# A change to a kernel

A Trainium2 kernel in Tile. Each change is traced through the code before it is run; then its result is given, and at the end why.

## The inputs

From the reference program:

~~~python
D_MODEL = 1024
BATCH = 1
SEQ = 128
DEPTH = 1
DEC_BATCH = 1
DEC_SEQ = 1024
PAST_LEN = 128
GRID_W = 64
MIX_WIDTH = D_MODEL
LRU_WIDTH = MIX_WIDTH // 2
LRU_BLOCKS = 8
LRU_BLOCK_W = LRU_WIDTH // LRU_BLOCKS
LRU_CONV_WIDTH = 4
LRU_CONV_PAD_LEFT = 2
LRU_C = 8.0
RET_WIDTH = MIX_WIDTH - LRU_WIDTH
RET_HEADS = 4
RET_HEAD_DIM = RET_WIDTH // RET_HEADS
RET_CHUNK = 128
IN_WIDTH = 2 * LRU_WIDTH + 4 * RET_WIDTH
FFN_HIDDEN = ((8 * D_MODEL // 3 + 127) // 128) * 128
FFN_CONV_WIDTH = 3
N_MOD = 6
EPS = 1e-6
kernel_name = 'hymba_rglru_retention_convffn_dit_step'
~~~

The reference program's inputs, by name, type and shape:

~~~text
x_prompt: float32 [1, 128, 1024]
x_sample: float32 [1, 1024, 1024]
state_lru_fw: float32 [1, 1, 512]
state_lru_bw: float32 [1, 1, 512]
state_ret_fw: float32 [1, 1, 4, 128, 128]
state_ret_bw: float32 [1, 1, 4, 128, 128]
c: float32 [1, 1024]
c_ctx: float32 [1024]
norm1_w: float32 [1, 1024]
w_mod: float32 [1, 1024, 6144]
b_mod: float32 [1, 6144]
w_in: float32 [1, 1024, 3072]
lru_conv_w: float32 [1, 4, 512]
lru_conv_b: float32 [1, 512]
lru_wa_fw: float32 [1, 8, 64, 64]
lru_ba_fw: float32 [1, 512]
lru_wx_fw: float32 [1, 8, 64, 64]
lru_bx_fw: float32 [1, 512]
lru_lambda_fw: float32 [1, 512]
lru_wa_bw: float32 [1, 8, 64, 64]
lru_ba_bw: float32 [1, 512]
lru_wx_bw: float32 [1, 8, 64, 64]
lru_bx_bw: float32 [1, 512]
lru_lambda_bw: float32 [1, 512]
ret_decay_fw: float32 [1, 4]
ret_decay_bw: float32 [1, 4]
ret_gn_w: float32 [1, 512]
w_out: float32 [1, 1024, 1024]
norm2_w: float32 [1, 1024]
ffn_w_gate: float32 [1, 1024, 2816]
ffn_w_up: float32 [1, 1024, 2816]
ffn_conv_w: float32 [1, 3, 3, 2816]
ffn_conv_b: float32 [1, 2816]
ffn_w_down: float32 [1, 2816, 1024]
final_norm_w: float32 [1024]
~~~

## The kernel

This version passes the check below. Parts that the changes do not touch are left out, as marked.

~~~python
import numpy as np
import concourse.bass as bass
import concourse.tile as tile
from concourse import mybir
F32 = mybir.dt.float32
F32R = mybir.dt.float32r
BF16 = mybir.dt.bfloat16
AF = mybir.ActivationFunctionType
ALU = mybir.AluOpType
MUL, ADD, SUB = ALU.mult, ALU.add, ALU.subtract
D = 1024
T = 1152
NB = 3
BW = 384
NT = 9
KD = 8
LW = 512
FH = 2816
NF = 22
# ... lines 20 to 26 stand in the diff
SEQ = ('c1 m0 p0 x0 h0 m1 x1 h1 m2 x2 w1 c0 m3 x3 m4 x4 w2 m5 x5 l0 m6 x6 w3 p1 m7 x7 | '
       'y0 s0 t1 y1 s1 t2 l1 y2 s2 t3 y3 s3 t4 y4 s4 t5 y5 s5 t6 y6 s6 t7 y7 s7 t8 t0')
WARM, NU, CD = 4, 14, 1
PIN0 = True
PIN1 = False
PINH = True
PINS = False
G0 = 0
ND = (0, 6)
CPIN = ()
M0 = 9
FB = (6, 0, 1)
EXTRA = ((4, 'l', 0), (20, 'g', 0))
PA, PB = (), ()
PINL = True
PRE = (10, 300, 100)
PM = [(m, k) for m in (1, 2, 3) for k in range(0, 8, 2)]
TORD = (1, 2, 3, 0, 4, 5, 6, 7, 8)
ORDER = ("R0 L0 R0 L0 R0 L0 R0 R0 R1 L1 L0 R1 R0 L1 L1 R1 R1 R1 R1 L2 "
         "R2 L1 R2 L2 R2 R3 L2 R2 R2 R2 R3 L3 R3 R3 L3 R3 L3 R3 L2 L3")
FIRST = (0, 12, 16, 8)
class Rot:
    def __init__(self, views):
        self.v, self.i = views, -1
    def __call__(self):
        self.i += 1
        return self.v[self.i % len(self.v)]
def body(tc, I, O):
    nc = tc.nc
    V, S, G, PE, Q = nc.vector, nc.scalar, nc.gpsimd, nc.tensor, nc.sync
    from contextlib import ExitStack
    ctx = ExitStack()
    with ctx:
        cp_ = ctx.enter_context(tc.tile_pool(name="cst", bufs=1))
        wp = ctx.enter_context(tc.tile_pool(name="wp", bufs=1))
        hp = ctx.enter_context(tc.tile_pool(name="hp", bufs=16))
        pp = ctx.enter_context(tc.tile_pool(name="pp", bufs=1, space=bass.MemoryType.PSUM))
        dp = ctx.enter_context(tc.tile_pool(name="dp", bufs=1, space=bass.MemoryType.DRAM))
        ps = pp.tile([128, 8, 512], F32, name="ps")
        ysc = dp.tile([NT, KD, 128, 128], F32, name="ysc")
        x2sc = dp.tile([NT, 128, D], F32, name="x2sc")
        rvec = dp.tile([2, 4, 128], F32, name="rvec")
        tvec = dp.tile([4, 256], F32, name="tvec")
        mrow = dp.tile([2, 2, D], F32, name="mrow")
        hsc = dp.tile([6, 128, D], F32, name="hsc")
        asc = dp.tile([NF, 128, T], F32, name="asc")
# ... lines 73 to 80 left out
        def wr():
            return wp.tile([128, 1024], F32, name="wr", tag="wr", bufs=4)
        def wh():
            return wp.tile([128, 1024], F32R, name="wh", tag="wh", bufs=3)
        def wl():
            return wp.tile([128, 1024], F32R, name="wl", tag="wl", bufs=3)
        def wg():
            return wp.tile([128, 1024], F32, name="wg", tag="g", bufs=2)
        def wt():
            return wp.tile([128, 1024], F32, name="wt", tag="wt", bufs=2)
        def ht_(n=U, dt=F32R, name="h", h0=0):
            return hp.tile([128, HW], dt, name=name, tag="h")[:, h0:h0 + n]
        pj = tc.tile_pool(name="pj", bufs=1)
        pq = pj.__enter__()
        def u_(name, n=U, dt=F32):
            return pq.tile([128, n], dt, name=name, tag="u", bufs=NU)
        def t_(name, n, bufs):
            return pq.tile([128, n], F32, name=name, tag=name, bufs=bufs)
        Ac1, Bc1, rcol, ecol, negsp, halfsp, mc = (
            t_(n, w, 1) for n, w in (("Ac1", 16), ("Bc1", 16), ("rcol", 28), ("ecol", 28), ("negsp", 8), ("halfsp", 8), ("mc", 64)))
        def pc(o, n=1):
            return par[:, o:o + n]
        hh = [ht_(U + 2, name="hh", h0=HW - U - 2) for _ in range(KD)]
        hl = [ht_(U + 2, name="hl", h0=HW - U - 2) for _ in range(KD)]
# ... lines 105 to 109 left out
        sbk = Rot([6, 7])
        def mm(out, l, r, start, stop):
            PE.matmul(out, l, r, start=start, stop=stop, skip_group_check=True)
        after, last_load = None, [None]
        def prep(src, n=1024, new=None):
            with tc.high_priority(offset=PREP):
                raw, h, l = (a()[:, :n] for a in new or (wr, wh, wl))
                with tc.issue_after(after) if after else ExitStack():
                    last_load[0] = Q.dma_start(raw, src)
                S.activation(h, raw, AF.Copy)
                G.tensor_tensor(l, raw, h.bitcast(F32), SUB)
            return h, l
        def cols(b, shift):
            return slice(b * BW, (b + 1) * BW) if not shift else slice(0 if b == 0 else 2 + b * BW, 2 + (b + 1) * BW)
        def gemm_T(b0, w, xh, xl, shift=False):
            h, l = (a.rearrange("p (k m) -> p k m", m=128) for a in w)
            nk = len(xh)
# ... lines 127 to 146 left out
        def y_load(k):
            xb[k] = t_(*YT[k])
            with order():
                return Q.dma_start(xb[k], I["xt"][k, :, :BW])
# ... lines 151 to 158 left out
        def tok_load(t):
            raw = wg()
# ... lines 161 to 173 left out
        for _ in range(WARM):
# ... lines 175 to 178 left out
        PREP = 0
# ... lines 180 to 194 left out
        def wl_load(i):
            raw = wr()
# ... lines 197 to 212 left out
        def decays():
            sm = t_("sf", 128, 1)
            lamdec = pc(P_LAM, 16)
            na, y, s, s2, p = (sm[:, 16 * i:16 * i + 16] for i in range(1, 6))
# ... lines 217 to 238 left out
        def mod_dot(dst, k, raw, rows, junk, pin=False, cs=(1, 0), pool=()):
# ... lines 240 to 253 left out
        def scale(k, c, pin=False):
# ... lines 255 to 257 left out
        def shift(k):
            mod_dot(Bc1, k, msh[k], crow, mj(), pool=(0,) if k in PB else ())
            sh, bm = cond(Bc1, k), pc(P_BM + 8 + k)
            S.activation(hh[k][:, 0:2], sh, AF.Identity, bias=bm)
            V.scalar_tensor_tensor(hl[k][:, 0:2], sh, bm, hh[k][:, 0:2].bitcast(F32), ADD, SUB)
        def modulate(k, c, src, lo, hi, pin=False):
# ... lines 264 to 269 left out
        def norm(blks, b):
            n = len(blks)
            t0, nt = 3 * blks[0], 3 * n
# ... lines 273 to 293 left out
        def m_finish(kind, c, dst, cs, pin=False):
# ... lines 295 to 303 left out
        def part(k, js, blks, bank, by_tile):
            prod = [(j, i, w, x) for j in js for i, (w, x) in enumerate(zip((0, 0, 1), (hh, hl, hh)))]
            prod = [p + (blk,) for p in (prod if by_tile else sorted(prod, key=lambda q: q[1])) for blk in blks]
# ... lines 307 to 319 left out
        for k in range(KD):
# ... lines 321 to 323 left out
            if k < KD - 1:
                wf_prep(k + 1)
            if k >= CD:
                scale(k - CD, 0, True)
            part(k, range(4), (1, 2), lambda j, blk: 2 * j + blk - 1, k == KD - 1)
        wx_prep(0)
        loads(seq[1])
        for k in range(KD - CD, KD):
            scale(k, 0)
        for j, kind in enumerate("xkvq"):
            early[FIRST[j]] = [u_(kind + "0") for _ in range(2 if kind == "x" else 1)]
        FK = tuple(zip(FIRST, "xkvq", (0,) * 4)) + EXTRA
        def raw_out(i, b):
            S.activation(early[i][-1][:, BW:].rearrange("p (b n) -> p b n", b=2), ps[:, b:b + 2, 2:BW + 2], AF.Copy)
        for j in range(4):
            raw_out(FIRST[j], 2 * j)
        for n, (i, kind, c) in enumerate(EXTRA):
            for k in range(KD):
# ... lines 342 to 351 left out
        for k in range(KD):
            part(k, range(6), (0,), lambda j, blk: B0[j], k == KD - 1)
# ... lines 354 to 356 left out
        def complete(j):
# ... lines 358 to 360 left out
            cs = m_const(i, kind, c, ps[:, b, 0:2])
            V.tensor_tensor(dst[-1][:, :BW], ps[:, b, 2:BW + 2], SS[:, :BW], MUL)
            V.tensor_tensor(dst[-1][:, BW:], dst[-1][:, BW:], SS[:, BW:], MUL)
            if i in FIRST:
                m_finish(kind, c, dst, cs)
            else:
                late[i] = (kind, c, dst, cs)
# ... lines 368 to 370 left out
        for _ in range(G0):
            gb()
        vec = t_("sf", 128, 1)[:, 0:16]
        V.tensor_scalar(vec[:, 0:4], rcol[:, 4:8], pc(P_DL), None, ADD)
# ... lines 375 to 377 left out
        b = sbk()
        PE.transpose(ps[0:16, b, 0:128], vec, ident)
        vrow = t_("so", 128, 1)
        V.tensor_copy(vrow[0:16, :], ps[0:16, b, 0:128])
        for i in range(2):
            Q.dma_start(tvec[:, i * 128:(i + 1) * 128], vrow[4 * i:4 * i + 4, :])
            Q.dma_start(rvec[i], vrow[8 + 4 * i:12 + 4 * i, :])
        def mtile(i, kind, c):
            if i in early:
                if i in late:
                    m_finish(*late[i], pin=PINL)
                return early[i]
            dst = [u_(kind) for _ in range(2 if kind == "x" else 1)]
            w = prep(I["win"][i])
            g = gb()
            gemm_T(g, w, hh, hl, True)
            cs = m_const(i, kind, c, ps[:, g, 0:2])
            V.tensor_tensor(b3(dst[-1]), ps[:, g:g + NB, 2:BW + 2], b3(SS), MUL)
            m_finish(kind, c, dst, cs)
            return dst
        def mod_bg(m, k, dst, rows, junk, raw, pin=False):
            with tc.issue_after(after) if after and m < 4 else ExitStack():
                Q.dma_start(raw, I["wm"][m, k])
            mod_dot(dst, k, raw, rows, junk, pin, pool=(0,) if (m, k) in PM else ())
        def mod_gate(g, grow):
# ... lines 403 to 409 stand in the diff
        todo = [(m, k) for m in (1, 2, 3) for k in range(KD)]
        def mod_step():
            if not todo:
                return
            m, k = todo.pop(0)
            with tc.high_priority(offset=PREP):
                mod_bg(m, k, (Bc2, Ac2, gcol)[m - 1], crow, mj(), wg(), True)
            if m == 1:
                V.tensor_scalar(cond(Bc2, k), cond(Bc2, k), pc(P_BM + 16 + k), None, ADD)
            elif m == 2:
                V.tensor_scalar(cond(Ac2, k), cond(Ac2, k), b1c[:, 8 + k:9 + k], pc(P_N2 + k), ADD, MUL)
        def lru(c):
            wgt = prep(I["wgate"][c], 512)
            xc, lx = mtile(c, "x", c)
            cw = [pc(P_CW + 4 * j + c) for j in range(4)]
            for j in (0, 1, 3):
                for lo, hi in ((0, 128), (128, T)):
                    s, e = (lo + 2 - j, hi) if j < 2 else (lo, hi - 1)
                    V.scalar_tensor_tensor(xc[:, s:e], lx[:, s + j - 2:e + j - 2], cw[j], xc[:, s:e], MUL, ADD)
            xh, xl = u_("xh", dt=F32R), u_("xl", dt=F32R)
            S.activation(xh, xc, AF.Copy)
            V.tensor_tensor(xl, xc, xh.bitcast(F32), SUB)
            yield
            gw = [a.rearrange("p (g m) -> p g m", m=128) for a in wgt]
            def gate(i, dst):
                g = gb()
                gemm_T(g, (gw[0][:, i, :], gw[1][:, i, :]), [xh], [xl])
                S.activation(b3(dst), psg(g), AF.Sigmoid, bias=pc(P_GB + 4 * i + c))
            bufs = []
            for d in range(2):
                bufs.append((u_("P"), u_("Q")))
                gate(2 * d, bufs[d][0])
                gate(2 * d + 1, bufs[d][1])
            yield
            for d in range(2):
                P, Qq = bufs[d]
                Tt = u_("T")
                ns, hs = negsp[:, 4 * d + c:4 * d + c + 1], halfsp[:, 4 * d + c:4 * d + c + 1]
                h0 = pc(P_H0 + 4 * d + c)
                S.activation(Tt, P, AF.Tanh, scale=hs)
                S.activation(P, P, AF.Exp, scale=ns)
                V.tensor_tensor(Qq, Qq, xc, MUL)
                V.scalar_tensor_tensor(Tt, P, 1.0, Tt, ADD, MUL)
                V.scalar_tensor_tensor(P, Tt, 2.0, Tt, SUB, MUL)
                S.activation(P, P, AF.Sqrt, scale=-1.0)
                V.tensor_scalar(Tt, Tt, -1.0, 1.0, MUL, ADD)
                V.tensor_tensor(Qq, Qq, P, MUL)
                if d == 0:
                    V.tensor_tensor_scan(P[:, 0:128], Tt[:, 0:128], Qq[:, 0:128], 0.0, MUL, ADD)
                    V.tensor_tensor_scan(P[:, 128:], Tt[:, 128:], Qq[:, 128:], h0, MUL, ADD)
                    V.tensor_copy(nlru[:, c:c + 1], P[:, 0:1])
                else:
                    V.tensor_tensor_scan(P[:, 0:128][:, ::-1], Tt[:, 0:128][:, ::-1], Qq[:, 0:128][:, ::-1],
                                         0.0, MUL, ADD)
                    V.tensor_tensor_scan(P[:, 128:][:, ::-1], Tt[:, 128:][:, ::-1], Qq[:, 128:][:, ::-1],
                                         h0, MUL, ADD)
                    V.tensor_copy(nlru[:, 4 + c:5 + c], P[:, 127:128])
            Pf, Pb = bufs[0][0], bufs[1][0]
            V.tensor_tensor(Pf, Pf, Pb, ADD)
# ... lines 469 to 471 left out
            Q.dma_start(ysc[:, 2 * c].rearrange("t p i -> p t i"), Pf.rearrange("p (t i) -> p t i", i=128))
            yield
        def ret(h):
# ... lines 475 to 479 left out
            msk = t_("msk", BW, 1)
            tv = tvec[h:h + 1, :]
            Q.dma_start(msk[:, 0:128], bass.AP(tensor=tv.tensor, offset=tv.offset, ap=[[1, 128], [1, 128]]))
            for i in range(2):
                Q.dma_start(msk[:, 128 * (i + 1):128 * (i + 2)], rvec[i, h:h + 1].to_broadcast([128, 128]))
# ... lines 485 to 533 left out
            for blk in range(3):
                b = sbk()
                for i in range(3):
                    t = 3 * blk + i
                    mm(ps[:, b, i * 128:(i + 1) * 128], tl(RK, t), tl(RQ, t), True, True)
                am, qf, qb = t_("am", BW, 1), t_("qf", BW, 1), t_("qb", BW, 1)
                r3 = lambda v: v.rearrange("p (c n) -> p c n", n=128)
                V.tensor_tensor(r3(am), r3(ps[:, b, 0:BW]), bc(mT[:, ::-1]), MUL)
                qs = RQ[:, blk * BW:(blk + 1) * BW]
                V.tensor_tensor(r3(qf), r3(qs), bc(hf), MUL)
                V.tensor_tensor(r3(qb), r3(qs), bc(hb), MUL)
                bo = sbk()
                for i in range(3):
                    t = 3 * blk + i
                    c = t - 1
                    o = ps[:, bo, i * 128:(i + 1) * 128]
                    mm(o, tl(am, i), tl(RVN, t), True, c < 0)
                    if c >= 0:
                        mm(o, tl(qb, i), SB[:, c], False, False)
                        mm(o, tl(qf, i), SF[:, c], False, True)
                on = t_("kb", BW, 2)
                bnst, bnag, gsc = t_("bnst", 18, 2), t_("bnag", 6, 2), t_("gsc", 8, 2)
                ag = bnag.rearrange("p (c n) -> p c n", n=2)
                for i in range(3):
                    st = bnst[:, 6 * i:6 * i + 6]
                    V.bn_stats(st, ps[:, bo, i * 128:(i + 1) * 128])
                    V.bn_aggr(bnag[:, 2 * i:2 * i + 2], st)
                var, rstd = gsc[:, 0:3], gsc[:, 3:6]
                V.tensor_scalar(var, ag[:, :, 1], EPS, None, ADD)
                G.tensor_tensor(rstd, var, mh[:, 0:3], ALU.pow)
                for i in range(3):
                    V.tensor_scalar(tl(on, i), ps[:, bo, i * 128:(i + 1) * 128], bnag[:, 2 * i:2 * i + 1],
                                    rstd[:, i:i + 1], SUB, MUL)
                b = sbk()
                for i in range(3):
                    PE.transpose(ps[:, b, i * 128:(i + 1) * 128], tl(on, i), ident)
                sl = slice(blk * BW, (blk + 1) * BW)
                V.scalar_tensor_tensor(RG[:, sl], ps[:, b, 0:BW], pc(P_GN + h), RG[:, sl], MUL, MUL)
                Q.dma_start(ysc[3 * blk:3 * blk + 3, 2 * h + 1].rearrange("t p i -> p t i"),
                            RG[:, sl].rearrange("p (t i) -> p t i", i=128))
            yield
        gens = {"LR"[i] + str(c): f(c) for c in range(4) for i, f in enumerate((lru, ret))}
        for i, g in enumerate(ORDER.split()):
            PREP = PRE[1] if i >= PRE[0] else PRE[2]
            next(gens[g])
# ... lines 579 to 581 left out
        Q.dma_start(O["nlru"], nlru)
        mod_gate(0, t_("so", 128, 1))
        g1 = [wg(), wg()]
        pj.__exit__(None, None, None)
        fpc = tc.tile_pool(name="fp", bufs=1)
        fp = fpc.__enter__()
        xb0 = [fp.tile([128, KD, BW], F32R, name="xb%d" % i) for i in range(2)]
        xq = {q: [fp.tile([128, 4, BW], F32R, name="x%s%d" % (q, i)) for i in range(2)] for q in ("11", "21", "22")}
        woh = [ht_(D, name="woh") for _ in range(KD)]
        wol = [ht_(D, name="wol") for _ in range(KD)]
        Y = {}
        def y_load(t, part):
            if part == 0:
                Y[t] = (wh(), wl())
            y, (h, l) = wr(), Y[t]
            sl = slice(0, 768) if part == 0 else slice(768, 1024)
            ks = slice(0, 6) if part == 0 else slice(6, 8)
            Q.dma_start(y[:, sl].rearrange("p (k i) -> p k i", i=128), ysc[t, ks].rearrange("k p i -> p k i"))
            S.activation(h[:, sl], y[:, sl], AF.Copy)
            V.tensor_tensor(l[:, sl], y[:, sl], h[:, sl].bitcast(F32), SUB)
        def wo_prep(k):
            raw = wr()
            Q.dma_start(raw, I["wout"][k])
            S.activation(woh[k], raw, AF.Copy)
            G.tensor_tensor(wol[k], raw, woh[k].bitcast(F32), SUB)
        def nat(pair, xh, xl, w_h, w_l, first, last, hs=(0, 1)):
            for h in hs:
                for i, (a, w) in enumerate(((xh, w_h), (xh, w_l), (xl, w_h))):
                    mm(ps[:, pair + h, :], a, w[:, h * 512:(h + 1) * 512], first and i == 0, last and i == 2)
        def y_mm(t, k, pair):
# ... lines 612 to 620 stand in the diff
                            g1[c].rearrange("p (h n) -> p h n", h=2), MUL)
            V.tensor_tensor(xv, xv, tm, ADD)
            Q.dma_start(x2sc[t], xv)
            ss, rs = stat[:, t:t + 1], stat[:, 16 + t:17 + t]
            S.activation(tm, xv, AF.Square, accum_out=ss)
            V.tensor_scalar(ss, ss, 1.0 / D, EPS, MUL, ADD)
            G.tensor_tensor(rs, ss, mh[:, 0:1], ALU.pow)
            V.tensor_scalar(tm, xv, rs, None, MUL)
            ht = fp.tile([128, KD, 128], F32, name="ht", tag="ht")
            for q in range(2):
                b = sbk()
                for i in range(4):
                    k = 4 * q + i
                    PE.transpose(ps[:, b, i * 128:(i + 1) * 128], tm[:, k * 128:(k + 1) * 128], ident)
                for i in range(4):
                    k = 4 * q + i
                    S.activation(ht[:, k], ps[:, b, i * 128:(i + 1) * 128], AF.Identity,
                                 bias=Bc2[:, 8 * c + k:8 * c + k + 1], scale=Ac2[:, 8 * c + k:8 * c + k + 1])
            sl = slice(t % 3 * 128, (t % 3 + 1) * 128)
            parts = {0: ((xb0, ht),), 1: ((xq["11"], ht[:, 0:4]), (xq["21"], ht[:, 4:8])), 2: ((xq["22"], ht[:, 4:8]),)}
# ... lines 641 to 649 stand in the diff
        for t in range(3):
            pairs[t] = pr()
            y_load(t, 0)
        for k in range(6):
            wo_prep(k)
            for t in range(3):
                y_mm(t, k, pairs[t])
        wo_prep(6)
        wo_prep(7)
        for t in range(3):
            y_load(t, 1)
            for k in (6, 7):
                y_mm(t, k, pairs[t])
# ... lines 663 to 834 stand in the diff
            part = stat[:, 30:32]
            xv = n_("xv", 3)
            Q.dma_start(xv, x2sc[t])
            dst = O["yp"] if t == 0 else O["ys"][(t - 1) * 128:t * 128]
            tm, sq = n_("tm", 3), n_("sq")
            w = D // halves
            for h in range(halves):
                sl = slice(h * w, (h + 1) * w)
                with tc.high_priority(offset=EV):
                    V.tensor_tensor(hv(tm[:, sl]), ps[:, pair + h * (halves - 1):pair + h + 3 - halves, :],
                                    hv(g2[0 if t == 0 else 1][:, sl]), MUL)
                    V.tensor_tensor(tm[:, sl], tm[:, sl], xv[:, sl], ADD)
                S.activation(sq[:, sl], tm[:, sl], AF.Square, scale=1.0 / 32,
                             accum_out=ss if halves == 1 else part[:, h:h + 1])
            if halves > 1:
                V.scalar_tensor_tensor(ss, part[:, 0:1], EPS, part[:, 1:2], ADD, ADD)
            else:
                V.tensor_scalar(ss, ss, EPS, None, ADD)
            G.tensor_tensor(rs, ss, mh[:, 0:1], ALU.pow)
            for h in range(halves):
# ... lines 855 to 876 stand in the diff
                        Q.dma_start(g2[c], mrow[1, c:c + 1].to_broadcast([128, D]))
# ... lines 878 to 884 stand in the diff
    col = lambda a, n: np.asarray(a).reshape(n, 128).T
    d = {}
    d["x"] = np.concatenate([f["x_prompt"][0], f["x_sample"][0]], 0)
    d["xt"] = d["x"].T.reshape(8, 128, T)
    par = np.zeros((128, NP), np.float32)
    def put(o, a):
        par[:, o:o + a.shape[1]] = a
    put(P_N1, col(f["norm1_w"][0], 8))
    put(P_N2, col(f["norm2_w"][0], 8))
    put(P_CW, col(f["lru_conv_w"][0], 16))
    put(P_CB, col(f["lru_conv_b"][0], 4))
    for i, n in enumerate(("lru_ba_fw", "lru_bx_fw", "lru_ba_bw", "lru_bx_bw")):
        put(P_GB + 4 * i, col(f[n][0], 4))
    for i, s in enumerate(("fw", "bw")):
        put(P_LAM + 4 * i, col(f["lru_lambda_" + s][0], 4))
        put(P_H0 + 4 * i, col(f["state_lru_" + s][0, 0], 4))
    put(P_LAM + 8, np.repeat(np.concatenate([f["ret_decay_fw"], f["ret_decay_bw"]], 1), 128, axis=0))
    put(P_GN, col(f["ret_gn_w"][0], 4))
    bm = f["b_mod"][0].reshape(6, D)
    for i, m in enumerate((1, 0, 3, 4)):
        put(P_BM + 8 * i, col(bm[m], 8))
    put(P_FW, f["ffn_conv_w"][0].reshape(9, NF, 128).transpose(2, 1, 0).reshape(128, 9 * NF))
    put(P_FB, col(f["ffn_conv_b"][0], NF))
# ... lines 908 to 911 left out
    for i, m in enumerate((2, 5)):
# ... lines 913 to 916 left out
    wm = f["w_mod"][0].reshape(D, 6, 8, 128).transpose(1, 2, 3, 0)
    d["wm"] = wm[[1, 3, 4, 2, 5]]
    d["wms"] = wm[0]
    d["crow"] = np.concatenate([f["c_ctx"], f["c"][0]]).reshape(1, 2 * D)
    d["win"] = f["w_in"][0].reshape(8, 128, 24, 128).transpose(2, 1, 0, 3).reshape(24, 128, 1024)
    d["wfirst"] = d["win"][list(FIRST)].reshape(4, 128, 4, 2, 128).transpose(2, 1, 3, 0, 4).reshape(4, 128, 1024)
    wg = np.zeros((4, 128, 4, 128), np.float32)
    for i, n in enumerate(("lru_wa_fw", "lru_wx_fw", "lru_wa_bw", "lru_wx_bw")):
        for b in range(8):
            s = 64 * (b % 2)
            wg[b // 2, s:s + 64, i, s:s + 64] = f[n][0, b]
    d["wgate"] = wg.reshape(4, 128, 512)
    d["sret"] = np.stack([f["state_ret_fw"][0, 0], f["state_ret_bw"][0, 0]])
    d["wout"] = f["w_out"][0].reshape(2, 4, 128, D).transpose(1, 0, 2, 3).reshape(8, 128, D)
    g, u = (f[n][0].reshape(8, 128, NF, 128).transpose(2, 1, 0, 3).reshape(NF, 128, 1024)
            for n in ("ffn_w_gate", "ffn_w_up"))
    d["wffn"] = np.stack([g, u], 1)
    d["wdown"] = f["ffn_w_down"][0].reshape(NF, 128, D)
    d["fnw"] = f["final_norm_w"].reshape(1, D)
    return {k: np.ascontiguousarray(v) for k, v in d.items()}
def kernel(**inputs):
# ... lines 938 to 941 left out
    I = {n: nc.dram_tensor("in_" + n, a.shape, mybir.dt.from_np(a.dtype), kind="ExternalInput").ap()
         for n, a in arrays.items()}
    O = {n: nc.dram_tensor("out_" + n, s, F32, kind="ExternalOutput").ap() for n, s in _OUTS.items()}
    with tile.TileContext(nc, schedule_with_timeline_sim=True) as tc:
        body(tc, I, O)
# ... lines 947 to 951 left out
~~~

## The check

Each version is built for the chip and then run in the instruction-level simulator with its race detector on. The run must end, and the outputs must be finite and agree with the reference within bounds. A version can fail by a data race, a semaphore race, a deadlock, NaN or inf, wrong values, a read of memory that it has not written, or a refusal by the build. The simulator fills memory that was never written with NaN and refuses most reads of bytes that still belong to an earlier tile. Tile gives a tile its slot at its first write; tiles of one tag take their slots in the order in which the code first writes them, while other ready work may be reordered; a deadlock over slots is found when the kernel is built.

## Change 1, to the kernel above

~~~diff
--- before.py
+++ after.py
@@ -20,7 +20,7 @@
 EPS = 1e-6
 U = T
 HW = U + 16
-FW, EV, FD = 200, 150, 100
+EV, AD, TP = 150, 4, 300
 P_N1, P_N2, P_CW, P_CB, P_GB, P_LAM, P_H0, P_GN = 0, 8, 16, 32, 36, 52, 385, 68
 P_BM, P_FW, P_FB, P_NE, P_DL, P_C, P_BG = 72, 104, 302, 324, 352, 353, 369
 NP = 393
@@ -403,7 +403,7 @@
             for c in range(2):
                 v = gcol[:, 8 * c:8 * c + 8]
                 V.tensor_tensor(v, v, pc(P_BG + 8 * g, 8), ADD)
-            b = sbk()
+            b = 3 if g else sbk()
             PE.transpose(ps[0:16, b, 0:128], gcol, ident)
             S.activation(grow[0:16, 0:128], ps[0:16, b, 0:128], AF.Copy)
             Q.dma_start(mrow[g].rearrange("c (k n) -> (c k) n", n=128), grow[0:16, 0:128])
@@ -612,9 +612,12 @@
             h, l = Y[t]
             sl = slice(k * 128, (k + 1) * 128)
             nat(pair, h[:, sl], l[:, sl], woh[k], wol[k], k == 0, k == KD - 1)
-        def post(t, pair):
+        def x_row(t):
             xv = wr()
             Q.dma_start(xv, I["x"][t * 128:(t + 1) * 128])
+            return xv
+        def post(t, pair):
+            xv = x_row(t)
             tm = wt()
             c = 0 if t == 0 else 1
             V.tensor_tensor(tm.rearrange("p (h n) -> p h n", h=2), ps[:, pair:pair + 2, :],
@@ -641,9 +644,10 @@
             for (xh, xl), src in parts[t // 3]:
                 V.tensor_copy(xh[:, :, sl], src)
                 V.tensor_tensor(xl[:, :, sl], src, xh[:, :, sl].bitcast(F32), SUB)
-            if t >= 3:
+            if 3 <= t < 8:
                 Q.dma_start(hsc[t - 3].rearrange("p (k i) -> p k i", i=128), ht)
-        pr = Rot([0, 2, 4])
+            return ht
+        pr = Rot([0, 2, 4, 0, 2, 4, 2, 4, 0])
         for c in range(2):
             Q.dma_start(g1[c], mrow[0, c:c + 1].to_broadcast([128, D]))
         pairs = {}
@@ -663,172 +667,276 @@
             post(t, pairs[t])
         WO = (3, 6, 4, 7, 5, 8)
         y_load(WO[0], 0)
-        for j, t in enumerate(WO):
+        for j, t in enumerate(WO[:-1]):
             p_ = pr()
-            if j + 1 < len(WO):
-                y_load(WO[j + 1], 0)
+            y_load(WO[j + 1], 0)
             y_load(t, 1)
             for k in range(KD):
                 y_mm(t, k, p_)
             post(t, p_)
+        p_ = pr()
+        y_load(8, 1)
+        gr, ga = [], [fp.tile([128, U], F32, name="ga")]
+        pu = fp.tile([128, BW + D], F32, name="pu")
+        bw = lambda v, j: v[:, j * BW:(j + 1) * BW]
+        X = {q: [[v[:, k] for k in range(4)] for v in xq[q]] for q in xq}
+        X0 = [[v[:, k] for k in range(KD)] for v in xb0]
+        psf = ps.rearrange("p b n -> p (b n)")
+        cvp = psf[:, 0:U]
+        reg = Rot([ps[:, b, 0:BW] for b in range(3, 8)])
+        rs3 = lambda v: v[:, 128:].rearrange("p (r c) -> p r c", c=64)
+        class Pinned:
+            def __init__(self, e):
+                self.e = e
+            def __getattr__(self, op):
+                f = getattr(self.e, op)
+                return lambda *a, **k: tc.keep_in_program_order(f(*a, **k))
+        v_, s_, g_, pe_ = (Pinned(e) for e in (V, S, G, PE))
+        v3 = lambda v: v.rearrange("p (k m) -> p k m", m=128)
+        class Mat:
+            def __init__(self, p, m):
+                self.m, self.raw, self.w = m, [wr(), wr()], {}
+                for j in range(2):
+                    Q.dma_start(self.raw[j], I["wffn"][2 * p + j, m])
+            @property
+            def d(self):
+                return gr[2 * self.m:2 * self.m + 2]
+            def split(self, name, raw):
+                if name[0] == "n":
+                    h, l = wh(), wl()
+                else:
+                    h = wp.tile([128, 1024], F32R, name="sh", tag="g", bufs=2)
+                    l = wp.tile([128, 1024], F32R, name="sl", tag="wt", bufs=2)
+                for (o, i) in raw:
+                    s_.activation(h[:, o], i, AF.Copy)
+                for (o, i) in raw:
+                    g_.tensor_tensor(l[:, o], i, h[:, o].bitcast(F32), SUB)
+                f = [v3(v) for v in (h, l)]
+                a, b = ([v[:, 4 * j:4 * j + 4] for v in f] for j in range(2))
+                self.w.update({"n1": dict(n1=f, a11=a, a12=b), "n2": dict(n2=f, a22=b), "s12": dict(s1=a, s2=b),
+                               "s43": dict(s4=a, s3=b)}[name])
+            def n1(self):
+                self.split("n1", [(slice(0, 1024), self.raw[0])])
+            def n2(self):
+                self.split("n2", [(slice(0, 1024), self.raw[1])])
+            def sums(self, j, raw=None):
+                a11, a12, a21, a22 = (r[:, i * 512:(i + 1) * 512] for r in self.raw for i in range(2))
+                if j == 0:
+                    self.s = raw or fp.tile([128, D], F32, name="s12", tag="ht")
+                s1, s2 = self.s[:, :512], self.s[:, 512:]
+                for o, x, y, op in (((s1, a21, a22, ADD), (s2, s1, a11, SUB)), ((a11, a11, a21, SUB), (a12, a12, s2, SUB)))[j]:
+                    g_.tensor_tensor(o, x, y, op)
+            def s12(self):
+                self.split("s12", [(slice(0, 1024), self.s)])
+            def s43(self):
+                a = self.raw[0]
+                self.split("s43", [(slice(0, 512), a[:, 512:]), (slice(512, 1024), a[:, :512])])
+            def prod(self, o, w, x, first):
+                w = self.w[w]
+                nk = len(x[0])
+                for k in range(nk):
+                    for i, (a, b) in enumerate(((0, 0), (0, 1), (1, 0))):
+                        pe_.matmul(o, w[a][:, k, :], x[b][k], start=first and k == 0 and i == 0,
+                                   stop=k == nk - 1 and i == 2, skip_group_check=True)
+            def b0(self, j):
+                o = reg()
+                self.prod(o, "n%d" % (j + 1), X0, True)
+                s_.activation(bw(self.d[j], 0), o, AF.Copy)
+            def p1(self):
+                self.A = reg()
+                self.prod(self.A, "a11", X["11"], True)
+                self.p = tmp("p1")
+                s_.activation(self.p, self.A, AF.Copy)
+            def p2(self):
+                self.prod(self.A, "a12", X["21"], False)
+                s_.activation(bw(self.d[0], 1), self.A, AF.Copy)
+            def p6(self):
+                self.B = reg()
+                self.prod(self.B, "s2", X["t2"], True)
+                self.u = tmp("u6")
+                v_.tensor_tensor(self.u, self.p, self.B, ADD)
+            def p5(self):
+                self.C = reg()
+                self.prod(self.C, "s1", X["t1"], True)
+            def r5(self):
+                self.v = tmp("u5")
+                v_.tensor_tensor(self.v, self.p, self.C, ADD)
+            def p7(self):
+                self.prod(self.B, "s3", X["t3"], False)
+                v_.tensor_tensor(bw(self.d[1], 2), self.v, self.B, ADD)
+            def p3(self):
+                self.prod(self.C, "s4", X["22"], False)
+                v_.tensor_tensor(bw(self.d[0], 2), self.u, self.C, ADD)
+            def p4(self):
+                self.prod(self.B, "a22", X["t4"], False)
+                v_.tensor_tensor(bw(self.d[1], 1), self.p, self.B, ADD)
+        def tmp(name):
+            return bw(pu, ("p1", "u6", "u5").index(name))
+        class Conv:
+            def __init__(self, n):
+                self.n, self.g, self.u, self.o = n, gr[n % 2], gr[2 + n % 2], ga[n % 2]
+                self.j = iter([(j, c) for j in range(9) if j != 4 for c in range(1 + (j // 3 == 1))])
+            def center(self):
+                n = self.n
+                s_.activation(cvp, self.g, AF.Identity, bias=pc(P_FB + n), scale=pc(P_FW + 9 * n + 4))
+            def taps(self, n):
+                gs, cs, g = rs3(self.g), rs3(cvp), self.g
+                for j, c in [next(self.j) for _ in range(n)]:
+                    dr, dc = j // 3 - 1, j % 3 - 1
+                    wt_ = pc(P_FW + 9 * self.n + j)
+                    if c:
+                        o = cvp[:, max(0, -dc):128 - max(0, dc)]
+                        v_.scalar_tensor_tensor(o, g[:, max(0, dc):128 - max(0, -dc)], wt_, o, MUL, ADD)
+                        continue
+                    rl, rh, cl, ch = max(0, -dr), 16 - max(0, dr), max(0, -dc), 64 - max(0, dc)
+                    o = cs[:, rl:rh, cl:ch]
+                    v_.scalar_tensor_tensor(o, gs[:, rl + dr:rh + dr, cl + dc:ch + dc], wt_, o, MUL, ADD)
+            def gelu(self):
+                s_.activation(self.o, cvp, AF.Gelu_apprx_tanh)
+            def gated(self):
+                v_.tensor_tensor(self.o, self.o, self.u, MUL)
+                Q.dma_start(asc[self.n], self.o)
+        dw = []
+        def w_down():
+            raw, h, l = wr(), wh(), wl()
+            Q.dma_start(raw, I["wdown"][len(dw) % NF])
+            s_.activation(h, raw, AF.Copy)
+            g_.tensor_tensor(l, raw, h.bitcast(F32), SUB)
+            dw.append((h, l))
+        def a_prep(i):
+            a = at()
+            raw, h, l = (bw(a, j) for j in range(3))
+            Q.dma_start(raw.bitcast(F32), asc[i % NF][:, i // NF * BW:(i // NF + 1) * BW])
+            s_.activation(h, raw.bitcast(F32), AF.Copy)
+            v_.tensor_tensor(l, raw.bitcast(F32), h.bitcast(F32), SUB)
+            ah.append((h, l))
+        ah = []
+        class Down:
+            n1 = n2 = staticmethod(w_down)
+            def s43(self):
+                for i in range(AD):
+                    a_prep(i)
+            def __getattr__(self, a):
+                return lambda *x: None
+        def matrix(M, nx, cA, cB, m):
+            if m:
+                cA.center()
+            else:
+                cA.gated()
+                cB.taps(5)
+            nx.n1()
+            nx.sums(0)
+            M.b0(0)
+            if m:
+                cA.taps(5)
+            M.p1()
+            if not m:
+                cB.gelu()
+            M.p6()
+            if m:
+                cA.taps(5)
+            else:
+                cB.gated()
+            M.p5()
+            M.r5()
+            nx.s12()
+            if m:
+                cA.gelu()
+            M.p2()
+            if m:
+                cB.center()
+            nx.n2()
+            nx.sums(1)
+            M.p7()
+            if m:
+                cB.taps(4)
+            M.b0(1)
+            M.p3()
+            if m:
+                cB.taps(1)
+            nx.s43()
+            M.p4()
+        Ma = Mat(0, 0)
+        Ma.n1()
+        Ma.n2()
+        for k in range(KD):
+            y_mm(8, k, p_)
+        gr += [ht_(dt=F32, name="gr") for _ in range(3)]
         t123 = [[ht_(name="t") for _ in range(2)] for _ in range(4)]
         t4 = [ht_(name="t") for _ in range(3)]
-        gr = [ht_(dt=F32, name="gr") for _ in range(4)]
-        ga = [ht_(dt=F32, name="ga"), fp.tile([128, U], F32, name="ga")]
-        bw = lambda v, j: v[:, j * BW:(j + 1) * BW]
+        gr.insert(0, ht_(dt=F32, name="gr"))
+        ga.append(ht_(dt=F32, name="ga"))
         def xt(T, hl):
-            return [bw(t123[k][hl], T - 1) if T < 4 else bw(t4[(4 * hl + k) // 3], (4 * hl + k) % 3) for k in range(4)]
-        X = {q: [[v[:, k] for k in range(4)] for v in xq[q]] for q in xq}
+            return [bw(t123[k][hl], T - 1) if T < 4 else bw(t4[hl], k) if k < 3 else bw(t4[2], hl) for k in range(4)]
         X.update({"t%d" % T: [xt(T, hl) for hl in range(2)] for T in range(1, 5)})
-        X0 = [[v[:, k] for k in range(KD)] for v in xb0]
-        def t_build(i):
-            a, b = wg(), wg()
-            Q.dma_start(a, hsc[i])
-            Q.dma_start(b, hsc[3 + i])
+        def t_sum(i, a, b):
             a, b = (v.rearrange("p (k i) -> p k i", i=128) for v in (a, b))
-            tt = [wt().rearrange("p (k q i) -> p k q i", q=4, i=128) for _ in range(2)]
+            tt = [v[:, BW:].rearrange("p (k q i) -> p k q i", q=3, i=128) for v in gr[2:4]]
+            r4 = gr[1][:, BW:BW + 512].rearrange("p (k i) -> p k i", i=128)
             for j, t in enumerate(tt):
                 f, g = slice(2 * j, 2 * j + 2), slice(4 + 2 * j, 6 + 2 * j)
                 V.tensor_tensor(t[:, :, 0], b[:, f], a[:, f], SUB)
                 V.tensor_tensor(t[:, :, 1], b[:, g], t[:, :, 0], SUB)
                 V.tensor_tensor(t[:, :, 2], b[:, g], b[:, f], SUB)
-                V.tensor_tensor(t[:, :, 3], a[:, g], t[:, :, 1], SUB)
+                V.tensor_tensor(r4[:, f], a[:, g], t[:, :, 1], SUB)
+            return i, tt, r4
+        def t_split(i, tt, r4):
             sl = slice(i * 128, (i + 1) * 128)
             for k in range(4):
                 src = tt[k // 2][:, k % 2]
                 h, l = (v.rearrange("p (q n) -> p q n", n=BW)[:, :, sl] for v in t123[k])
-                S.activation(h, src[:, 0:3], AF.Copy)
-                V.tensor_tensor(l, src[:, 0:3], h.bitcast(F32), SUB)
-                h, l = X["t4"][0][k][:, sl], X["t4"][1][k][:, sl]
-                S.activation(h, src[:, 3], AF.Copy)
-                V.tensor_tensor(l, src[:, 3], h.bitcast(F32), SUB)
-        psf = ps.rearrange("p b n -> p (b n)")
-        cvp = psf[:, 0:U]
-        reg = Rot([psf[:, U:U + BW]] + [ps[:, b, 0:BW] for b in range(3, 8)])
-        rs3 = lambda v: v[:, 128:].rearrange("p (r c) -> p r c", c=64)
-        def ffn_w(src1, src2):
-            hi = tc.high_priority(offset=FW)
-            hi.__enter__()
-            raw = [wr(), wr()]
-            for r, s_ in zip(raw, (src1, src2)):
-                Q.dma_start(r, s_)
-            a11, a12, a21, a22 = (r[:, j * 512:(j + 1) * 512] for r in raw for j in range(2))
-            s12, s34 = wr(), wr()
-            G.tensor_tensor(s12[:, :512], a21, a22, ADD)
-            G.tensor_tensor(s12[:, 512:], s12[:, :512], a11, SUB)
-            G.tensor_tensor(s34[:, :512], a11, a21, SUB)
-            G.tensor_tensor(s34[:, 512:], a12, s12[:, 512:], SUB)
-            out = []
-            for n, r in enumerate((raw[0], s12, s34, raw[1])):
-                if n % 3 == 0:
-                    h, l = wh(), wl()
-                else:
-                    h = wp.tile([128, 1024], F32R, name="sh", tag="g", bufs=2)
-                    l = wp.tile([128, 1024], F32R, name="sl", tag="wt", bufs=2)
-                S.activation(h, r, AF.Copy)
-                G.tensor_tensor(l, r, h.bitcast(F32), SUB)
-                out.append([v.rearrange("p (k m) -> p k m", m=128) for v in (h, l)])
-            hi.__exit__(None, None, None)
-            n1, s12, s34, n2 = out
-            f = lambda w, j: [v[:, 4 * j:4 * j + 4] for v in w]
-            return dict(n1=n1, n2=n2, a11=f(n1, 0), a12=f(n1, 1), a22=f(n2, 1), s1=f(s12, 0), s2=f(s12, 1),
-                        s3=f(s34, 0), s4=f(s34, 1))
-        def prod(o, w, x, first):
-            nk = len(x[0])
-            for k in range(nk):
-                for i, (a, b) in enumerate(((0, 0), (0, 1), (1, 0))):
-                    mm(o, w[a][:, k, :], x[b][k], first and k == 0 and i == 0, k == nk - 1 and i == 2)
-        def tmp(name):
-            return fp.tile([128, BW], F32, name=name, tag=name)
-        class Pair:
-            def __init__(self, w, d):
-                self.w, self.d = w, d
-            def b0(self, j):
-                o = reg()
-                prod(o, self.w["n%d" % (j + 1)], X0, True)
-                S.activation(bw(self.d[j], 0), o, AF.Copy)
-            def p1(self):
-                self.A = reg()
-                prod(self.A, self.w["a11"], X["11"], True)
-                self.p = tmp("p1")
-                S.activation(self.p, self.A, AF.Copy)
-            def p2(self):
-                prod(self.A, self.w["a12"], X["21"], False)
-                S.activation(bw(self.d[0], 1), self.A, AF.Copy)
-            def p6(self):
-                self.B = reg()
-                prod(self.B, self.w["s2"], X["t2"], True)
-                self.u = tmp("u6")
-                with tc.high_priority(offset=EV):
-                    V.tensor_tensor(self.u, self.p, self.B, ADD)
-            def p5(self):
-                self.C = reg()
-                prod(self.C, self.w["s1"], X["t1"], True)
-                self.v = tmp("u5")
-                with tc.high_priority(offset=EV):
-                    V.tensor_tensor(self.v, self.p, self.C, ADD)
-            def p7(self):
-                prod(self.B, self.w["s3"], X["t3"], False)
-                with tc.high_priority(offset=EV):
-                    V.tensor_tensor(bw(self.d[1], 2), self.v, self.B, ADD)
-            def p4(self):
-                prod(self.B, self.w["a22"], X["t4"], False)
-                with tc.high_priority(offset=EV):
-                    V.tensor_tensor(bw(self.d[1], 1), self.p, self.B, ADD)
-            def p3(self):
-                prod(self.C, self.w["s4"], X["22"], False)
-                with tc.high_priority(offset=EV):
-                    V.tensor_tensor(bw(self.d[0], 2), self.u, self.C, ADD)
-            def run(self, steps):
-                for s_ in steps.split():
-                    if s_ in "01":
-                        self.b0(int(s_))
-                    else:
-                        getattr(self, s_)()
-        STEPS = "p1 p6 p5 0 p7 p2 1 p4 p3"
-        def conv(n, g):
-            S.activation(cvp, g, AF.Identity, bias=pc(P_FB + n), scale=pc(P_FW + 9 * n + 4))
-            gs, cs = rs3(g), rs3(cvp)
-            for j in range(9):
-                dr, dc = j // 3 - 1, j % 3 - 1
-                if dr == 0 and dc == 0:
-                    continue
-                wt_ = pc(P_FW + 9 * n + j)
-                rl, rh, cl, ch = max(0, -dr), 16 - max(0, dr), max(0, -dc), 64 - max(0, dc)
-                o = cs[:, rl:rh, cl:ch]
-                V.scalar_tensor_tensor(o, gs[:, rl + dr:rh + dr, cl + dc:ch + dc], wt_, o, MUL, ADD)
-                if dr == 0:
-                    o = cvp[:, max(0, -dc):128 - max(0, dc)]
-                    V.scalar_tensor_tensor(o, g[:, max(0, dc):128 - max(0, -dc)], wt_, o, MUL, ADD)
-            S.activation(ga[n % 2], cvp, AF.Gelu_apprx_tanh)
-        def gated(n, u):
-            V.tensor_tensor(ga[n % 2], ga[n % 2], u, MUL)
-            Q.dma_start(asc[n], ga[n % 2])
-        def ffn_pair(p, m):
-            return Pair(ffn_w(I["wffn"][2 * p, m], I["wffn"][2 * p + 1, m]), gr[2 * m:2 * m + 2])
-        for i in range(3):
-            t_build(i)
+                S.activation(h, src, AF.Copy)
+                V.tensor_tensor(l, src, h.bitcast(F32), SUB)
+            for v, ks in ((t4[0:2], slice(0, 3)), ((t4[2], t4[2][:, BW:]), slice(3, 4))):
+                h, l = (a[:, :(ks.stop - ks.start) * BW].rearrange("p (k n) -> p k n", n=BW)[:, :, sl] for a in v)
+                S.activation(h, r4[:, ks], AF.Copy)
+                V.tensor_tensor(l, r4[:, ks], h.bitcast(F32), SUB)
+        def h_load(t, v):
+            with tc.high_priority(offset=300):
+                Q.dma_start(v, hsc[t - 3])
+            return v
+        Ma.b0(0)
+        Ma.b0(1)
+        t0 = t_sum(0, h_load(3, ga[0][:, :D]), h_load(6, pu[:, BW:]))
+        ht8 = post(8, p_).rearrange("p k i -> p (k i)")
+        t_split(*t0)
+        h4, h7, h5 = h_load(4, wg()), h_load(7, wg()), h_load(5, ga[1][:, :D])
+        Mb = Mat(0, 1)
+        Mb.n1()
+        Ma.p1()
+        Ma.p2()
+        Mb.b0(0)
+        Mb.b0 = (lambda f: lambda j: f(j) if j else None)(Mb.b0)
+        Ma.sums(0, ga[0][:, :D])
+        t_split(*t_sum(1, h4, h7))
+        t_split(*t_sum(2, h5, ht8))
+        Ma.s12()
+        Ma.sums(1)
+        Ma.s43()
+        Ma.p6()
+        Ma.p5()
+        Ma.r5()
+        Mb.n2()
+        Ma.p7()
+        Mb.sums(0)
+        Mb.s12()
+        Mb.sums(1)
+        Ma.p3()
+        Mb.s43()
+        Ma.p4()
+        at = Rot([v for k in t123 for v in k] + t4)
         for p in range(NF // 2):
-            ffn_pair(p, 0).run(STEPS if p else "0 1 p1 p6 p5 p7 p2 p4 p3")
-            for j in range(2):
-                conv(2 * p + j, gr[j])
-            ffn_pair(p, 1).run(STEPS)
-            for j in range(2):
-                gated(2 * p + j, gr[2 + j])
+            cA, cB = Conv(2 * p), Conv(2 * p + 1)
+            Ma = Mat(p + 1, 0) if p + 1 < NF // 2 else Down()
+            matrix(Mb, Ma, cA, cB, 1)
+            if p + 1 < NF // 2:
+                Mb = Mat(p + 1, 1)
+                matrix(Ma, Mb, cA, cB, 0)
         fpc.__exit__(None, None, None)
         p2 = ctx.enter_context(tc.tile_pool(name="p2", bufs=1))
         n_ = lambda name, bufs=1, dt=F32: p2.tile([128, D], dt, name=name, tag=name, bufs=bufs)
         hv = lambda v: v.rearrange("p (h n) -> p h n", n=512)
-        def a_prep(n, g):
-            a = ht_(dt=F32R, name="a")
-            raw, h, l = (bw(a, j) for j in range(3))
-            with tc.high_priority(offset=FD):
-                Q.dma_start(raw.bitcast(F32), asc[n][:, g * BW:(g + 1) * BW])
-                S.activation(h, raw.bitcast(F32), AF.Copy)
-                V.tensor_tensor(l, raw.bitcast(F32), h.bitcast(F32), SUB)
-            return h, l
         crow = g2 = fnw = None
-        PREP = FD
         def out_tile(t, pair):
             halves = 2 if t == NT - 1 else 1
             ss, rs = stat[:, t:t + 1], stat[:, 16 + t:17 + t]
@@ -855,22 +963,33 @@
                 sl = slice(h * w, (h + 1) * w)
                 V.scalar_tensor_tensor(tm[:, sl], tm[:, sl], rs, fnw[:, sl], MUL, MUL)
                 Q.dma_start(dst[:, sl], tm[:, sl])
-        pd = Rot([0, 2, 4, 6])
+        cA.gated()
+        cB.taps(5)
+        pairs = ((6, 4, 0), (2, 6, 4), (0, 2, 6))
+        def d_mm(g, n, i):
+            h, l = (v[:, i * 128:(i + 1) * 128] for v in ah[g * NF + n])
+            nat(pairs[g][i], h, l, *dw[g * NF + n], n == 0, n == NF - 1)
         for g in range(3):
-            pairs = [pd() for _ in range(3)]
             for n in range(NF):
-                w = prep(I["wdown"][n])
-                ah, al = a_prep(n, g)
-                for i in range(3):
-                    sl = slice(i * 128, (i + 1) * 128)
-                    nat(pairs[i], ah[:, sl], al[:, sl], w[0], w[1], n == 0, n == NF - 1)
+                j = g * NF + n
+                if j + AD < 3 * NF:
+                    a_prep(j + AD)
+                if len(dw) < 3 * NF:
+                    w_down()
+                for i in range(2 if j < 3 else 3):
+                    d_mm(g, n, i)
+                if j == 2:
+                    cB.gelu()
+                    cB.gated()
+                    for m in range(3):
+                        d_mm(g, m, 2)
                 if g == 0 and n == 3:
                     crow = [n_("crow", 2) for c in range(2)]
                     for c in range(2):
                         crow_load(c)
                 if g == 0 and 4 <= n < 12:
                     mod_bg(4, n - 4, gcol, crow, n_("mj2", 1, BF16), n_("mw", 2))
-                if g == 0 and n == 12:
+                if g == 0 and n == 16:
                     mod_gate(1, n_("sq"))
                     g2 = [n_("g2", 2), n_("g2", 2)]
                     for c in range(2):
@@ -878,7 +997,7 @@
                     fnw = n_("fnw")
                     Q.dma_start(fnw, I["fnw"].to_broadcast([128, D]))
             for i in range(3):
-                out_tile(3 * g + i, pairs[i])
+                out_tile(3 * g + i, pairs[g][i])
 _OUTS = {"yp": (128, D), "ys": (1024, D), "nlru": (128, 8), "nret_fw": (4, 128, 128), "nret_bw": (4, 128, 128)}
 def _pack(inputs):
     f = {k: np.asarray(v, dtype=np.asarray(v).dtype) for k, v in inputs.items()}
~~~

### Trace

1. Hunks in order.
 - Constants: `FW, FD` go; `AD, TP = 4, 300` come.
 - `mod_gate`: PSUM bank 3 when `g` is 1.
 - `post`: `x_row` is split out, `ht` is returned, and `hsc` is stored only for t 3 to 7.
 - `pr`: nine explicit entries.
 - The WO loop stops before tile 8.
 - New `Pinned`, `Mat`, `Conv`, `Down` and `matrix`, using tags wr (4), wh (3), wl (3), g (2), wt (2), ht (1) and h (16), PSUM banks 0-2 as `cvp`, and `reg` on banks 3-7.
 - The `t_build` replacement uses parts of `gr`.
 - The final loop has fixed `pairs`, `a_prep` over the t tiles, `w_down` prefetch and deferred third-row products; `mod_gate(1)` moves to n == 16.

2. `pr` and PSUM before the FFN. Tiles 0, 1, 2 take pairs 0, 2, 4; then 3, 6, 4, 7, 5, 8 take 0, 2, 4, 2, 4, 0. Tile 8 is on banks 0-1. `Ma.b0(0)` is on bank 3, `b0(1)` on 4, `Ma.p1` on 5, `Mb.b0(0)` on 6, `p6` on 7, `p5` on 3. Does an open group share a bank? A stays on 5 through `p2`, B on 7 through `p7` and `p4`, C on 3 through `p3`; no second `start` falls there meanwhile. In the steady state, five regions per matrix go to five banks, and each is read before its next turn.

3. Tag h, 16 slots. `woh` and `wol` fill them until `y_mm(8, ...)`. New tiles: 3 gr + 8 t123 + 3 t4 + 1 gr + 1 ga = 16. After `gr.insert(0, ...)`, `gr[1:4]` are the first three. This balances, and no later `ht_` call is printed.

4. T sums. `t_sum(0)` reads tiles 3 and 6 from `ga[0]` and `pu[:, BW:]`. `hsc` indices 0 and 3 are written for them, and 1, 4, 2 for tiles 4, 7, 5. Tile 8 comes from `ht8`. `gr[2:4][:, BW:]` is 768 wide, 2*3*128, and r4 is 512 wide, 4*128. `Mb.b0(0)` writes only `gr[2][:, 0:384]`, so it does not meet tt. Each region is written before it is read.

5. Weight splits. s1 = a21+a22, s2 = s1-a11, and raw[0] becomes a11-a21 and a12-s2. `n1` reads raw[0] before `sums(1)` overwrites it. `s43` puts a12-s2 first, named s4, and a11-a21 second, named s3; this matches the removed `s34`. The values are unchanged.

6. Slots in the steady FFN. wh holds M.n1, M.n2 and nx.n1. `nx.n2()` needs the slot of M.n1, whose readers `b0(0)`, `p1`, `p2` are earlier in the text. `nx.s12()` follows `p6` and `p5`; `nx.s43()` follows `p7` and `p3`. Tag ht with one slot: `nx.sums(0)` comes after M's own `sums(1)`, run in the previous matrix. wr holds 2 + 2. No cycle here.

7. Conv taps. The iterator yields 8 + 2 = 10 entries. cA takes 5 + 5; cB takes 4 + 1 + 5. `cB.center()` follows `cA.gelu()` on `cvp`. `cB.taps(5)` reads `gr[1]` in the m = 0 matrix before `p7` rewrites part of it. This is consistent.

8. The tail, first the a side. `Down.s43` runs `a_prep(0..3)` over t123[0..1], whose readers `p5`, `p6`, `p7` are earlier; `p4` reads t4 only. At j = 7 `a_prep(11)` rewrites the tile of ah[0], whose last reader `d_mm(g, 0, 2)` is at j == 2. `asc[20]` and `asc[21]` are read at j = 16 and 17, after both `gated` calls. This side has room.

9. The tail, the weight side. Can `w_down` run as far ahead as the text asks? `Down.n1` and `n2` make dw[0] and dw[1]. At j = 0, `if len(dw) < 3 * NF: w_down()` makes dw[2]; at j = 1 dw[3]; at j = 2 dw[4]. Each takes a tile from `tag="wh", bufs=3` and one from `tag="wl", bufs=3`, with no other user of those tags between. dw[0], dw[1], dw[2] hold the three slots, so dw[3] needs the slot of dw[0].

10. When is dw[0] released? Its readers are `d_mm(0, 0, i)`. The line `for i in range(2 if j < 3 else 3)` runs only i = 0, 1 at j = 0. The third, `d_mm(g, m, 2)` with m = 0, stands under `if j == 2`, after `cB.gelu()` and `cB.gated()`. So dw[0] lives until that matmul finishes.

11. What does that matmul wait on? `pairs[0][2]` is 0, so it writes banks 0 and 1 of `ps`. `cvp = psf[:, 0:U]` covers banks 0, 1 and part of 2. `cB.gelu()` reads `cvp` through `s_.activation(self.o, cvp, ...)`. The matmul must follow that read, or it would destroy the convolution of channel block 21.

12. What does the gelu wait on? `s_` is `Pinned(S)`, and each call goes through `tc.keep_in_program_order`. `w_down` does `s_.activation(h, raw, AF.Copy)`, also pinned on ScalarE. In the text the dw[3] copy (j = 1) and dw[4] copy (j = 2) precede the gelu (j == 2, after `w_down`). The Trainium skill's PSUM page states that ScalarE's queue is strict FIFO, so the gelu cannot start while the dw[3] copy in front of it is blocked.

13. The circle: the copy into dw[3].h is that tile's first write and needs dw[0]'s slot; the slot needs `d_mm(0, 0, 2)`; that matmul needs `cB.gelu()`; the gelu is pinned behind the copy. Could another slot come free? dw[1] and dw[2] also have their i = 2 products in the same deferred group. Could the gelu be hoisted? Both calls go through `s_`, so the pin forbids it. The first trip is enough to meet it, on every schedule.

14. Remaining places. `mod_gate(1)` on bank 3: group 0 uses pairs 6, 4, 0, so banks 2-3 are idle at n == 16. `cA.gated()` uses `ga[0]`, an `fp` tile, after `fpc.__exit__`; the printed lines do not show how the builder treats a late accessor, so this stays open. The deferred sums keep n order (m = 0, 1, 2, then n = 3), with `start` at n == 0, so the arithmetic there would be right.

15. Weighing. The late access to `ga[0]` is a possible objection that cannot be settled from the printed lines. The slot circle in steps 9 to 13 depends only on `bufs=3`, the pinned ScalarE order and the shared banks 0-1, so it ranks first. The forecast is that the build finds a deadlock over the wh slots at the start of the down projection.

Verdict before the run: it deadlocks (chance of passing: 5 in 100).

### Result

The version deadlocked.

~~~text
DeadlockException: Deadlock detected!
Tile wh_8711 (needed by I-8714, InstActivation from kernel.py::693) is waiting for a slot of tag 'wh' (without tag= or offset=, a tile's tag is its name) of pool 'wp' (bufs=3); all of that tag's slots are held by wh_8494, wh_8589, wh_8690.
Tile wr_8838 (needed by I-8841, InstDMACopy from kernel.py::802) is waiting for a slot of tag 'wr' (without tag= or offset=, a tile's tag is its name) of pool 'wp' (bufs=4); all of that tag's slots are held by wr_8710, wr_8731, wr_8773, wr_8806.
Tile xv_9968 (needed by I-9969, InstDMACopy from kernel.py::945) is waiting for a slot of tag 'xv' (without tag= or offset=, a tile's tag is its name) of pool 'p2' (bufs=3); all of that tag's slots are held by xv_9341, xv_9352, xv_9363.
If the tiles on a line above must be live at the same time, raise bufs= for their tag or give some of them another tag.
  line 1064, in kernel: with tile.TileContext(nc, schedule_with_timeline_sim=True) as tc:
~~~

## Trying a fix

Steps 9 to 13 found this fault. `wh_8711` is the tile of dw[3], and its copy I-8714 is the blocked pinned activation; `wh_8494`, `wh_8589` and `wh_8690` are dw[0], dw[1] and dw[2]. A repair must write dw[3] and dw[4] after `cB.gelu()` and the deferred readers.

~~~diff
--- before.py
+++ after.py
@@ -975,5 +975,5 @@
                 if j + AD < 3 * NF:
                     a_prep(j + AD)
-                if len(dw) < 3 * NF:
+                if len(dw) < 3 * NF and j not in (1, 2):
                     w_down()
                 for i in range(2 if j < 3 else 3):
@@ -984,4 +984,6 @@
                     for m in range(3):
                         d_mm(g, m, 2)
+                        if m < 2:
+                            w_down()
                 if g == 0 and n == 3:
                     crow = [n_("crow", 2) for c in range(2)]
~~~

The gelu no longer has the dw[3] copy in front of it. dw[3] is now written after all three readers of dw[0], and dw[4] after those of dw[1]; the list has five entries before j == 3, as before, so the indices and the total of 66 stand. The `wr` and `xv` waits should clear with it. The remaining risk is what the deadlock hid: the late use of `ga[0]` after `fpc.__exit__`, and values in the tail. A pass is more likely than not. Chance of passing: 80 in 100.

The patched version passed the check.

The run confirms that a passing order exists with three slots; the patched version was not run on a chip. The patch cures the fault and keeps the pins and the deferred products, but writes dw[3] and dw[4] after the gelu, where the change wrote them before it. The first cause's "must write dw[3] and dw[4] after `cB.gelu()`" is too strong: slots from another tag, such as `tag="g", bufs=2` and `tag="wt", bufs=2`, could also hold them.

## Why change 1 failed

The rule, in the text of the check: a tile takes its slot at its first write, and tiles of one tag are first written in code order. So a pinned first write must not wait for a reader that itself waits for a later pinned operation on that engine. The first kernel loaded these weights through unpinned `prep`, finished the convolutions before this loop and ran all three products per n with none put off.

On a chip. The build stops while the instructions are being ordered, so no program exists and nothing reaches a chip.

The trace in hindsight. Steps 9 to 13 decided it and hold. Recounted: 16 tiles of tag h, 10 taps, 11 tiles in `at`, banks 0, 1 and part of 2 for `cvp`. Step 14 left open the use of `ga[0]` by `cA.gated()` after `fpc.__exit__`; the patched version keeps that call there and passes, so the check accepts it.

To carry over. When a change puts off the last readers of a prefetched tile until some engine instruction has run, count the tiles first written before that instruction against `bufs`, and check whether a pinned write of one more tile stands in front of it on the same engine.
